# A change to a kernel

A Trainium2 kernel in raw Bass. Each change is traced through the code before it is run; then its result is given, and at the end why.

## The inputs

From the reference program:

~~~python
D_MODEL = 1024
BATCH = 1
SEQ = 1024
DEPTH = 1
CHUNK = 64
Q_BLOCK = 128
EPS = 1e-6
DA_HEADS = 4
DA_HEAD_DIM = 64
DA_V_DIM = 2 * DA_HEAD_DIM
DA_WIDTH = DA_HEADS * DA_V_DIM
ALIBI_MAX = 8.0
RET_HEADS = 4
RET_QK_DIM = 64
RET_V_DIM = 128
RET_WIDTH = RET_HEADS * RET_V_DIM
MIX_WIDTH = DA_WIDTH + RET_WIDTH
DA_Q_COLS = DA_HEADS * 2 * DA_HEAD_DIM
DA_K_COLS = DA_HEADS * 2 * DA_HEAD_DIM
DA_V_COLS = DA_WIDTH
RET_Q_COLS = RET_HEADS * RET_QK_DIM
RET_K_COLS = RET_HEADS * RET_QK_DIM
RET_V_COLS = RET_WIDTH
RET_G_COLS = RET_WIDTH
IN_COLS = DA_Q_COLS + DA_K_COLS + DA_V_COLS + RET_Q_COLS + RET_K_COLS + RET_V_COLS + RET_G_COLS
MOE_GROUPS = 4
MOE_EXPERTS_PER_GROUP = 8
MOE_EXPERTS = MOE_GROUPS * MOE_EXPERTS_PER_GROUP
MOE_TOP_K = 2
MOE_HIDDEN = 512
MOE_BLOCK = 128
N_MIXERS = 4
D_FF = 4 * D_MODEL
RMS_EPS = 1e-6
CONV_KERNEL = 31
SHORT_CONV = 3
FOX_HEADS = 16
FOX_HEAD_DIM = D_MODEL // FOX_HEADS
GLA_HEADS = 4
GLA_DK = D_MODEL // 2
GLA_DV = D_MODEL
def setup_inputs(seed=0):
    out = dict(first_inputs(seed))
    for name, value in second_inputs(seed + 1).items():
        if name != "x":
            out[name + "_2"] = value
    return out
def setup_inputs(seed=0):
    import zlib
    import numpy as np
    out = dict(_drawn_inputs(seed))
    spreads = {}
    factors = {'da_lambda_q2': 8.0,
     'router_group_b': 4.538,
     'router_expert_b': 3.091,
     'a_b_in_2': 4.532,
     'a_ln_b_2': 5.151,
     'a_b_out_2': 3.086}
    for name, (base, spread) in spreads.items():
        noise = np.random.default_rng([zlib.crc32(name.encode()), seed]).standard_normal(out[name].shape)
        drawn = base * np.exp(spread * noise) if base else spread * noise
        out[name] = __import__('jax').numpy.asarray(drawn.astype(out[name].dtype))
    for name, factor in factors.items():
        out[name] = (out[name] * factor).astype(out[name].dtype)
    return out
~~~

## The kernel

This version passes the check below. Parts that the changes do not touch are left out, as marked.

~~~python
import math
from contextlib import ExitStack
import numpy as np
import concourse.bass as bass
from concourse import mybir
F32 = mybir.dt.float32
F16 = mybir.dt.float16
BF16 = mybir.dt.bfloat16
I32 = mybir.dt.int32
ALU = mybir.AluOpType
ACT = mybir.ActivationFunctionType
AX = mybir.AxisListType
P = 128
S = 1024
D = 1024
TT = S // P
KT = D // P
NH = 4
DH = 64
DV = 128
CHUNK = 64
EPS = 1e-6
NE = 32
NG = 4
EG = NE // NG
HID = 512
DFF = 4 * D
TAPS = 31
LAMBDA_INIT = 0.8 - 0.6 * math.exp(-0.3 * 0)
WS = 64.0
IWS = 1.0 / WS
UC = 512
UK = 4
SLOTS = 4
BLK_MAX = NE + 15
NOVER = BLK_MAX - NE
PH = 4
CG = P // PH
MC = S // PH
ND = 9
NCG = D // (P // PH)
WD = ND * P
DENSE_A = 16
def constants():
    p = np.arange(P)
    slopes = 2.0 ** (-8.0 * np.arange(1, NH + 1) / NH)
    lg = np.log1p(-(2.0 ** (-5.0 - np.arange(NH))))
    rel = p[None, :] - p[:, None]
    by_bank = [0, 2, 1, 3]
    dec = np.where(rel[:, None, :] >= 0, np.exp(lg[None, :, None] * np.maximum(rel, 0)[:, None, :]), 0.0) * DH ** -0.5
    dec = dec[:, by_bank]
    kdec = np.repeat(np.exp(lg[None, :] * (P - 1 - p)[:, None]) * DH ** -0.5, DH, axis=1)
    head_of = lambda t: 2 * t + (p // DH)
    qdec = np.stack([np.where((p // DH == h % 2)[:, None], np.exp(lg[h] * (p + 1.0))[None, :], 0.0)
                     for h in range(NH)], axis=1)
    cdec = np.stack([np.repeat(np.exp(lg[head_of(t)] * P)[:, None], DV, axis=1) for t in range(2)], axis=1)
# ... lines 57 to 63 stand in the diff
                     for s in slopes], axis=1)
    half = np.concatenate([np.eye(P), corr.reshape(P, -1), np.triu(np.ones((P, P)), 1), np.ones((P, P))],
                          axis=1).astype(np.float32)
    half = np.ascontiguousarray((half.view(np.uint32) >> 16).astype(np.uint16)).view(np.float32)
    pos_k = np.stack([np.arange(S) - (S - P), np.ones(S)])
    pos_q = np.stack([np.repeat(slopes, P), np.concatenate([-s * p for s in slopes])])
    pos = np.zeros((P, S + NH * P), np.float16)
    pos[0:2] = np.concatenate([pos_k, pos_q], axis=1)
    blk = (p[:, None] // (P // PH) == p[None, :] // (P // PH)).astype(np.float32)
    return {"c_blk": blk, "c_ret": ret.astype(np.float32), "c_misc": misc.astype(np.float32), "c_half": half, "c_pos": pos}
RET_COLS = NH * P + NH * DH + NH * P + 2 * DV
M_ID, M_IO, M_IOB = 0, P, 2 * P
M_REV = M_IOB + BLK_MAX + 1
M_TOK = M_REV + NE
M_EPS = M_TOK + TT
M_ONE = M_EPS + 1
MISC_COLS = M_ONE + P
class Chain:
    def __init__(self, engine, sem, base=0):
        self.engine, self.sem, self.n, self.base = engine, sem, 0, base
    def done(self, instruction):
        self.n += 1
        instruction.then_inc(self.sem, 1)
        self.engine.wait_ge(self.sem, self.base + self.n)
def build(nc, a, out):
    with ExitStack() as ctx:
        def sb(name, cols, dt=F32, rows=P):
            return ctx.enter_context(nc.sbuf_tensor(name, [rows, cols], dt))
        def sem(name):
            return ctx.enter_context(nc.semaphore(name))
        H = sb("resid", TT * D)[:, :].rearrange("p (t d) -> p t d", t=TT)
        XTF = sb("xt", 2 * KT * S // 2)
        XH = XTF[:, 0:4096].bitcast(F16).rearrange("p (k t) -> p k t", k=KT)
        XL = XTF[:, 4096:8192].bitcast(F16).rearrange("p (k t) -> p k t", k=KT)
        stage = sb("stage", SLOTS * UK * UC)
        split = sb("split", SLOTS * 2 * UK * UC, F16)
        AR = sb("arena", 12288)
        xnf = sb("xn", 2 * D)
        xn = xnf[:, :].rearrange("p (b d) -> p b d", b=2)
        junk = sb("junk", D)
        gb = sb("gb", D)
        misc = sb("misc", MISC_COLS)
        halfw = sb("half", 7 * P // 2)
        Z = sb("zone", 2304)
        cols = sb("cols", 512)
        ident = misc[:, M_ID:M_ID + P]
        eps = misc[:, M_EPS:M_EPS + 1]
        half = halfw[:, :].bitcast(BF16)
        identb = half[:, 0:P]
        corr = half[:, P:P + NH * P].rearrange("p (h k) -> p h k", h=NH)
        tri = half[:, 5 * P:6 * P]
        onesb = half[:, 6 * P:7 * P]
        ret = Z[:, 0:RET_COLS]
        decT = ret[:, 0:512].rearrange("p (b c) -> p b c", b=2)
        kdec = ret[:, 512:768]
        qdec = ret[:, 768:1280].rearrange("p (t j c) -> p t j c", t=2, j=2)
        cdec = ret[:, 1280:1536]
        pos = Z[:, RET_COLS:RET_COLS + (S + NH * P) // 2].bitcast(F16)
        pos_k = pos[:, 0:S]
        pos_q = pos[:, S:S + NH * P].rearrange("p (h q) -> p h q", h=NH)
        ss = cols[:, 0:8]
        std = cols[:, 8:16]
        rstd = cols[:, 16:24]
        ss4, std4, rst4 = cols[:, 24:28], cols[:, 28:32], cols[:, 32:36]
        lsum, lexp, neglam = cols[:, 36:38], cols[:, 38:40], cols[:, 40:41]
        c1 = cols[:, 41:42]
        negmax, rows_sum, rows_rec = cols[:, 64:128], cols[:, 128:192], cols[:, 192:256]
        ssA, stdA, rstA = cols[:, 256:288], cols[:, 288:320], cols[:, 320:352]
        subg = cols[:, 384:512]
        wk = cols[:, 64:80].rearrange("p (k t) -> p k t", k=2)
        tok_of = cols[:, 96:96 + BLK_MAX + 1].bitcast(I32)
        idx2 = cols[:, 144:146].bitcast(I32)
        idx = [cols[:, 144 + i:145 + i].bitcast(I32) for i in range(2)]
        dest_of = cols[:, 164:164 + BLK_MAX + 1].bitcast(I32)
        dst = [cols[:, 212 + i:213 + i].bitcast(I32) for i in range(2)]
        over_e = cols[0:1, 146:146 + NOVER + 1].bitcast(I32)
        n_over = cols[0:1, 162:163].bitcast(I32)
# ... lines 141 to 183 left out
        xn_rows = nc.dram_tensor("xn_rows", (S, D), F32, kind="Internal").ap()
        y_rows = nc.dram_tensor("y_rows", (2 * S, D), F32, kind="Internal").ap()
        x2_rows = nc.dram_tensor("x2_rows", (S, D), F32, kind="Internal").ap()
# ... lines 187 to 266 left out
        s_gx = [sem(f"x_gathered{i}") for i in range(2)]
# ... lines 268 to 276 left out
        s_sx = sem("store_index_column")
        s_rows = sem("gather_rows_cleared")
        s_gi = sem("first_gathers_issued")
# ... lines 280 to 287 left out
        s_ys = [sem(f"y_stored{i}") for i in range(2)]
# ... lines 289 to 398 left out
        def xt_hi(act, r, t):
            act.wait_ge(s_tr, TT * r + t + 1)
            dst = xh2(t) if r == 4 else XH[:, :, t * P:(t + 1) * P]
            nc.scalar.activation(dst, tpair(t % 2), ACT.Copy).then_inc(s_xh, 1)
# ... lines 403 to 414 left out
        def chunk_dest(c, ft, tk):
            tok = slice(tk * 512, tk * 512 + 512)
            return [lambda: (QR if ft < 2 else KR)[:, ft % 2, tok], lambda: VR[:, tk, :], lambda: SG[:, tk, :],
                    lambda: (QQ[0][:, ft, tok], ql(ft)[:, tok]), lambda: (KK[0][:, ft, tok], KL0[:, ft, tok]),
# ... lines 419 to 438 left out
        def expert_load(sp, kind, e):
            s0 = {"up": 0, "gate": 2, "down": 4}[kind]
            for i in range(2):
                s = s0 + i
                src = a["w_" + kind][bass.ds(2 * e + i, 1), :, :].rearrange("o p c -> (o p) c")
                if not (isinstance(e, int) and BASE[s] + e == 0):
# ... lines 445 to 447 left out
        def expert_hi(act, s, e):
            act.wait_ge(s_wl[s], 16 * (BASE[s] + 1) + 16 * e)
            if not (isinstance(e, int) and e == 0):
# ... lines 451 to 456 left out
        def expert_product(pe, bank, s0, e, lh, ll, done, between=None):
# ... lines 458 to 543 left out
        def mlp_hi(act, s, c):
            act.wait_ge(s_wl[s], 16 * (RM + 1) + 16 * c)
            if isinstance(c, int) and c == 0:
# ... lines 547 to 578 left out
            off[0] += n
            if len(shape) == 2:
                return v.rearrange("p (a b) -> p a b", a=shape[0])
            if len(shape) == 3:
                return v.rearrange("p (a b c) -> p a b c", a=shape[0], b=shape[1])
            return v
        BIG = 1e38
        rL = work(TT * 36, TT, 36)
        rG, rE = rL[:, :, 0:NG], rL[:, :, NG:NG + NE]
        rgm, rgx = work(TT), work(TT)
        rgo = work(TT * NG, TT, NG)
        rex = work(TT * NG, TT, NG)
        rEm = work(TT * NE, TT, NE)
        rtmp = work(TT * NE, TT, NE)
        roh = [work(TT * NE, TT, NE) for _ in range(2)]
        rm = [work(TT), work(TT)]
        rix = work(2 * TT, 2, TT)
        rde, rgs = work(TT), work(TT)
        rM = work(TT * NE // 2).bitcast(BF16).rearrange("p (t e) -> p t e", t=TT)
        rex_t = work(1)
        rcmp = work(NE)
        rexb = work(P // 2).bitcast(BF16)
        rthr = work(8)
        rrank, rbq, rst_ = work(2 * TT, 2, TT), work(2 * TT, 2, TT), work(2 * TT, 2, TT)
        rblk, rpos, rv = work(2 * TT, 2, TT), work(2 * TT, 2, TT), work(2 * TT, 2, TT)
        rc7 = work(2 * TT * 7, 2 * TT, 7)
        rinc = work(NE)
        rov = work((NOVER + 1) * NE, NOVER + 1, NE)
        rbe = work(NOVER + 1)
        row = work(2 * TT, 2, TT)
        rsec = work(BLK_MAX + 1)
        off[0] = 2700
        rA = work(2 * TT * P // 2).bitcast(F16).rearrange("p (n c) -> p n c", n=2 * TT)
        rB = junk[:, 0:TT * (BLK_MAX + 1)].bitcast(F16).rearrange("p (n c) -> p n c", n=2 * TT)
        def bc(ap, n):
            return ap.unsqueeze(2).to_broadcast([P, ap.shape[1], n])
        def router(dve, ch):
            V_ = nc.vector
            io, iob = misc[:, M_IO:M_IO + P], misc[:, M_IOB:M_IOB + BLK_MAX + 1]
            rev = misc[:, M_REV:M_REV + NE]
            tok = misc[:, M_TOK:M_TOK + TT]
            dve.wait_ge(s_lg, 1)
            ch.done(V_.scalar_tensor_tensor(
                out=rL, in0=PS[:, 0, 0:TT * 36].rearrange("p (t c) -> p t c", t=TT), scalar=IWS,
                in1=rb.unsqueeze(1).to_broadcast([P, TT, 36]), op0=ALU.mult, op1=ALU.add))
            ch.done(V_.tensor_reduce(rgm, rG, AX.X, ALU.max))
            ch.done(V_.tensor_tensor(rex, rG, bc(rgm, NG), ALU.subtract))
            V_.tensor_scalar(rgo, rex, 0.0, None, ALU.is_ge).then_inc(s_rd, 1)
            dve.wait_ge(s_rd, 1)
            ch.done(V_.tensor_tensor(rgo, rgo, rev[:, NE - NG:NE].unsqueeze(1).to_broadcast([P, TT, NG]), ALU.mult))
            ch.done(V_.tensor_reduce(rgx, rgo, AX.X, ALU.max))
            ch.done(V_.tensor_tensor(rgo, rgo, bc(rgx, NG), ALU.is_equal))
            rE4 = [rE[:, :, g * EG:(g + 1) * EG] for g in range(NG)]
            for g in range(NG):
                V_.tensor_tensor(rEm[:, :, g * EG:(g + 1) * EG], rE4[g], bc(rgo[:, :, g], EG), ALU.mult)
            ch.done(V_.tensor_scalar(rtmp[:, :, 0:NG], rgo, BIG, -BIG, ALU.mult, ALU.add))
            for g in range(NG):
                part = rEm[:, :, g * EG:(g + 1) * EG]
                i = V_.tensor_tensor(part, part, bc(rtmp[:, :, g], EG), ALU.add)
            ch.done(i)
            for k in range(2):
                if k:
                    ch.done(V_.scalar_tensor_tensor(out=rEm, in0=roh[0], scalar=-BIG, in1=rEm,
                                                    op0=ALU.mult, op1=ALU.add))
                ch.done(V_.tensor_reduce(rm[k], rEm, AX.X, ALU.max))
                ch.done(V_.tensor_tensor(roh[k], rEm, bc(rm[k], NE), ALU.is_ge))
                ch.done(V_.tensor_tensor(roh[k], roh[k], rev.unsqueeze(1).to_broadcast([P, TT, NE]), ALU.mult))
                ch.done(V_.tensor_reduce(rix[:, k, :], roh[k], AX.X, ALU.max))
                ch.done(V_.tensor_tensor(roh[k], roh[k], bc(rix[:, k, :], NE), ALU.is_equal))
            V_.tensor_tensor(rde, rm[1], rm[0], ALU.subtract).then_inc(s_rd, 1)
            ch.done(V_.tensor_scalar(rix, rix, -1.0, float(NE), ALU.mult, ALU.add))
            V_.tensor_tensor(rM, roh[0], roh[1], ALU.add).then_inc(s_rt, 1)
            dve.wait_ge(s_rx, 2)
            ch.done(V_.tensor_reduce(rgs, rex, AX.X, ALU.add))
            ch.done(V_.tensor_scalar(rm[0], rde, 1.0, None, ALU.add))
            ch.done(V_.tensor_tensor(rgs, rgs, rm[0], ALU.mult))
            ch.done(V_.reciprocal(wk[:, 0, :], rgs))
# ... lines 656 to 662 stand in the diff
            for k in range(2):
# ... lines 664 to 670 stand in the diff
            ch.done(V_.tensor_reduce(rbq.rearrange("p k t -> p (k t)"), rc7, AX.X, ALU.add))
            ch.done(V_.scalar_tensor_tensor(out=rpos, in0=rbq, scalar=-float(P), in1=rrank,
                                            op0=ALU.mult, op1=ALU.add))
            for k in range(2):
                V_.tensor_scalar(row[:, k, :], tok, float(k * S - 2 * S), None, ALU.add)
            dve.wait_ge(s_rp, 2)
            for k in range(2):
                ch.done(V_.tensor_tensor(rtmp, PS[:, 3, 0:NE].unsqueeze(1).to_broadcast([P, TT, NE]), roh[k],
                                         ALU.mult))
                ch.done(V_.tensor_reduce(rst_[:, k, :], rtmp, AX.X, ALU.add))
            ch.done(V_.tensor_copy(rinc, PS[:, 3, NE:2 * NE]))
            ch.done(V_.tensor_tensor(rv, rst_, rbq, ALU.add))
            ch.done(V_.tensor_tensor(rv, rv, rix, ALU.subtract))
            ch.done(V_.tensor_scalar(rblk, rbq, 0.0, None, ALU.is_gt))
            ch.done(V_.scalar_tensor_tensor(out=rv, in0=rv, scalar=float(NE - 1), in1=rblk,
                                            op0=ALU.add, op1=ALU.mult))
            ch.done(V_.tensor_tensor(rblk, rv, rix, ALU.add))
            V_.tensor_tensor(rA, io.unsqueeze(1).to_broadcast([P, 2 * TT, P]),
                             bc(rpos.rearrange("p k t -> p (k t)"), P), ALU.is_equal)
            ch.done(V_.tensor_tensor(rB, iob.unsqueeze(1).to_broadcast([P, 2 * TT, BLK_MAX + 1]),
                                     bc(rblk.rearrange("p k t -> p (k t)"), BLK_MAX + 1), ALU.is_equal))
            for k in range(2):
                i = V_.tensor_tensor(rB[:, k * TT:(k + 1) * TT, :], rB[:, k * TT:(k + 1) * TT, :],
                                     bc(row[:, k, :], BLK_MAX + 1), ALU.mult)
            i.then_inc(s_rt, 1)
            dve.wait_ge(s_rp, 3)
            rows = PS[:, 0, 0:BLK_MAX + 1]
            ch.done(V_.tensor_scalar(rsec, rows, -float(S), -float(S), ALU.is_ge, ALU.mult))
            V_.scalar_tensor_tensor(out=idx2, in0=rows[:, 0:2], scalar=2.0 * S, in1=rsec[:, 0:2],
                                    op0=ALU.add, op1=ALU.add)
            V_.scalar_tensor_tensor(out=tok_of, in0=rows, scalar=2.0 * S, in1=rsec, op0=ALU.add, op1=ALU.add)\
                .then_inc(s_slots, 1)
            V_.tensor_scalar(dest_of, rows, 2.0 * S, None, ALU.add)
            ch.done(V_.tensor_tensor(rov[0:1], rinc[0:1, :].unsqueeze(1).to_broadcast([1, NOVER + 1, NE]),
                                     iob[0:1, 0:NOVER + 1].unsqueeze(2).to_broadcast([1, NOVER + 1, NE]),
                                     ALU.is_le))
            ch.done(V_.tensor_reduce(rbe[0:1, :], rov[0:1], AX.X, ALU.add))
            V_.tensor_scalar(over_e, rbe[0:1, :], float(NE - 1), None, ALU.min)
            V_.tensor_copy(n_over, rinc[0:1, NE - 1:NE]).then_inc(s_slots, 1)
        @block.sync
        def _(sp):
            for t in range(TT):
                sp.dma_start(H[:, t, :], a["x"][t]).then_inc(s_x[t], 16)
                if t == 0:
                    sp.dma_start(misc[:, :], a["c_misc"]).then_inc(s_misc, 16)
                    sp.dma_start(gb[:, :], a["gains"][0:1, :].to_broadcast([P, D])).then_inc(s_gain, 16)
                if t in (1, 2):
                    load_unit(sp, t - 1)
            for n in range(2, 4):
                load_unit(sp, n)
            sp.dma_start(halfw[:, :], a["c_half"]).then_inc(s_const, 16)
            sp.dma_start(ret, a["c_ret"]).then_inc(s_const, 16)
            sp.dma_start(pos, a["c_pos"]).then_inc(s_const, 16)
            sp.dma_start(subg, a["subln_g"].to_broadcast([P, DV])).then_inc(s_const, 16)
            for j in range(4):
                sp.dma_start(lam_in[:, j * DH:(j + 1) * DH], a["lambdas"][j:j + 1, :].to_broadcast([P, DH]))\
                    .then_inc(s_const, 16)
            for n in range(4, DENSE_A):
                load_unit(sp, n)
            for t in range(TT):
                sp.wait_ge(s_tr, TT + t + 1)
                sp.dma_start(H[:, t, :], a["x"][t]).then_inc(s_x[t], 16)
            sp.dma_start(rw, a["router_w"]).then_inc(s_router_w, 16)
            sp.dma_start(rb, a["router_b"].to_broadcast([P, NG + NE])).then_inc(s_router_w, 16)
            sp.dma_start(gb[:, :], a["gains"][1:2, :].to_broadcast([P, D])).then_inc(s_gain, 16)
            expert_load(sp, "gate", 0)
            def body(e, q, first, last):
                expert_load(sp, "up", e)
                if first and q == 0:
                    expert_load(sp, "down", e)
                if not (last and q):
                    expert_load(sp, "gate", e + 1)
                if not (first and q == 0):
                    expert_load(sp, "down", e)
            pairs(body, sp)
            def over(j):
                e = sp.value_load(over_e[:, bass.ds(j, 1)], min_val=0, max_val=NE - 1)
                sp.wait_ge(s_wh[4], NE)
                sp.wait_ge(s_wo[4], NE)
                for u in range(6):
                    w = a[("w_gate", "w_up", "w_down")[u // 2]]
                    sp.dma_start(wO, w[bass.ds(2 * e + u % 2, 1), :, :].rearrange("o p c -> (o p) c"))\
                        .then_inc(s_ow, 16)
                    sp.wait_ge(s_ou, 6 * j + u + 1)
                sp.sem_inc(s_seen, 1)
# ... lines 756 to 763 left out
            for t in range(TT):
                if t >= 4:
                    sp.wait_ge(s_cmb, 2 * (t - 3))
                for k in range(2):
                    sp.dma_start(YG[t % 4][k], y_rows[k * S + t * P:k * S + (t + 1) * P, :]).then_inc(s_yg[t % 4], 16)
# ... lines 769 to 773 left out
            for m in range(SLOTS, 8):
                load_b(sp, m)
            sp.wait_ge(s_xn, 4 * TT)
            sp.dma_start(bo, a["gains"][5:6, :].to_broadcast([P, D])).then_inc(s_bo, 16)
            def phased(k):
                sp.wait_ge(s_cu, gated_done(k))
                for q in range(PH):
                    for s in range(PH):
                        sp.dma_start(U4[CG * s:CG * s + CG, PH * k + q, :], UN[k][CG * q:CG * q + CG, s, :])                            .then_inc(s_rb[k], 16)
            for k in range(4):
                phased(k)
            for m in range(8, 12):
                load_b(sp, m)
            for k in range(4, KT):
                phased(k)
            sp.wait_ge(s_x2s, 16 * TT)
            x2_phase = x2_rows.rearrange("(h p r) d -> r h p d", h=2, r=PH)
            for k in range(KT):
                sp.wait_ge(s_cl, k + 1)
                rows_back(sp, k, range(2), s_rb[k])
                sp.dma_start(H[:, k, :], x2_phase[k // 2, k % 2]).then_inc(s_x[k], 16)
            sp.dma_start(gb[:, :], a["gains"][4:5, :].to_broadcast([P, D])).then_inc(s_gain, 16)
            def body(c, last):
                for s in range(SLOTS):
                    sp.wait_ge(s_wh[s], RM + c)
                    sp.wait_ge(s_wo[s], RM + c)
                    src = a["w_mlp"][bass.ds(SLOTS * c + s, 1), :, :].rearrange("o p c -> (o p) c")
                    sp.dma_start(wstage(s), src).then_inc(s_wl[s], 16)
            mlp_chunks(sp, body)
            out_phase = out.rearrange("(h p r) d -> r h p d", h=2, r=PH)
            for t in range(TT):
                for n in range(2):
                    j = 8 + 2 * t + n
                    sp.wait_ge(s_free[j % 4], G_MLP + 6 * (NC - 1) + j // 4 + 1)
                sp.dma_start(out_phase[t // 2, t % 2], H[:, t, :]).then_inc(s_out, 16)
            sp.wait_ge(s_out, 16 * TT)
        @block.gpsimd
        def _(pool):
            nc.gpsimd.memset(zero, 0.0).then_inc(s_zero, 1)
            for b in range(4):
                pool.wait_ge(s_free[b], 8)
            pool.dma_start(QQ[1][high, :, :], QQ[0][high, :, :]).then_inc(s_mv, 16)
            for h in range(NH):
                pool.dma_start(QQ[1][low, h, :], ql(h)[high, :]).then_inc(s_mv, 16)
            pool.wait_ge(s_mv, 16 * 5)
            for h in range(NH):
                pool.dma_start(QQ[0][high, h, :], ql(h)[low, :]).then_inc(s_mv, 16)
            for b in range(4):
                pool.wait_ge(s_free[b], 10)
            for half in (low, high):
                pool.dma_start(KK[1][half, :, :], KK[0][high, :, :]).then_inc(s_mv, 16)
                for h in range(NH):
                    pool.dma_start(kl(1, h)[half, :], KL0[high, h, :]).then_inc(s_mv, 16)
            pool.wait_ge(s_mv, 16 * 19)
            pool.dma_start(KK[0][high, :, :], KK[0][low, :, :]).then_inc(s_mv, 16)
            pool.dma_start(KL0[high, :, :], KL0[low, :, :]).then_inc(s_mv, 16)
            for i in range(2):
                n = 14 + i
                pool.wait_ge(s_wh[n % SLOTS], n // SLOTS + 1)
                nc.gpsimd.tensor_scalar(wstage(n % SLOTS), wstage(n % SLOTS), WS, None, ALU.mult).then_inc(s_sc, 1)
                pool.wait_ge(s_sc, i + 1)
                nc.gpsimd.tensor_tensor(wlo(n % SLOTS), wstage(n % SLOTS), whi(n % SLOTS), ALU.subtract)\
                    .then_inc(s_wo[n % SLOTS], 1)
            for t in range(TT):
                pool.wait_ge(s_xn, 2 * TT + t + 1)
                pool.dma_start(xn_rows[t * P:(t + 1) * P, :], xn[:, t % 2, :]).then_inc(s_xs[t % 2], 16)
            for i in range(2):
                pool.wait_ge(s_xs[i], 16 * TT // 2)
            pool.wait_ge(s_lg, 1)
            nc.gpsimd.memset(XTF[:, 0:2048], 0.0).then_inc(s_rows, 1)
            pool.wait_ge(s_rows, 1)
            pool.wait_ge(s_slots, 1)
            pool.wait_ge(s_tr, 3 * TT)
            def gather(e, q):
                if not (isinstance(e, int) and e < 2):
                    nc.gpsimd.tensor_copy(idx[q], tok_of[:, bass.ds(e, 1)]).then_inc(s_ix, 1)
                    pool.wait_ge(s_ix, e - 1)
# ... lines 851 to 869 stand in the diff
            gather(2, 0)
            def body(e, q, first, last):
                if not last:
                    pool.wait_ge(s_xt, e + 2)
                    gather(e + 3, 1 - q)
                if not (first and q == 0):
                    store(e - 1, 1 - q)
            pairs(body, pool)
            store(NE - 1, 1)
            for i in range(2):
                pool.wait_ge(s_ys[i], 16 * NE // 2)
            pool.wait_ge(s_gx[0], 16 * (NE // 2 + 1))
            def over(j):
                nc.gpsimd.tensor_copy(idx[0], tok_of[:, bass.ds(j + NE, 1)]).then_inc(s_oix, 1)
                pool.wait_ge(s_oix, j + 1)
                pool.sem_inc(s_seen, 1)
                pool.indirect_dma_start(out=XO, out_offset=None, in_=xn_rows,
                                        in_offset=bass.IndirectOffsetOnAxis(ap=idx[0], axis=0),
                                        bounds_check=S - 1, oob_is_err=False).then_inc(s_ox, 16)
                pool.wait_ge(s_oy, j + 1)
                nc.gpsimd.tensor_copy(dst[0], dest_of[:, bass.ds(j + NE, 1)]).then_inc(s_sx, 1)
                pool.wait_ge(s_sx, j + NE + 1)
                pool.sem_inc(s_seen, 1)
                pool.indirect_dma_start(out=y_rows, out_offset=bass.IndirectOffsetOnAxis(ap=dst[0], axis=0),
                                        in_=y[0], in_offset=None,
                                        bounds_check=2 * S - 1, oob_is_err=False).then_inc(s_oys, 16)
                pool.wait_ge(s_oys, 16 * j + 16)
                pool.sem_inc(s_seen, 1)
            overflow(pool, over)
            pool.sem_inc(s_moe, 1)
            for n in range(NCG):
                if n == 0:
                    pool.wait_ge(s_x2, 1)
                if n >= 2:
                    pool.wait_ge(s_cwo, n - 1)
                pool.dma_start(wst[n % 2], a["conv_taps"][n]).then_inc(s_cw[n % 2], 16)
            for k in range(KT):
                pool.wait_ge(s_cl, k + 1)
                if k >= 2:
                    pool.wait_ge(s_zp[k % 2], 16 * PH * 2 * (k // 2))
                rows_back(pool, k, range(2, PH), s_zp[k % 2])
        @block.scalar
        def _(act):
            ch = Chain(act, s_act)
            act.wait_ge(s_zero, 1)
            ch.done(nc.scalar.activation(std[:, 0:1], zero[:, 0:1], ACT.Sqrt))
            act.wait_ge(s_misc, 16)
            for t in range(TT + 1):
                if t < TT:
                    act.wait_ge(s_x[t], 16)
                    norm_stats(act, ch, t)
                if t:
                    xt_hi(act, 0, t - 1)
                if t in SPLIT_AT:
                    split_hi(act, SPLIT_AT.index(t))
            def chunk(c):
                for g, ft, tk in chunk_groups(c):
                    if c == 2:
                        act.wait_ge(s_full[g % 4], g // 4 + 1)
                        if tk >= 2:
                            act.wait_ge(s_free[(g - 2) % 4], (g - 2) // 4 + 1)
                        nc.scalar.activation(xn[:, 0, (tk % 2) * 512:(tk % 2) * 512 + 512], PS[:, g % 4, :],
                                             ACT.Sigmoid, scale=IWS).then_inc(s_sig, 1)
                    elif c in (3, 4):
                        act.wait_ge(s_full[g % 4], g // 4 + 1)
                        nc.scalar.activation(chunk_dest(c, ft, tk)[0], PS[:, g % 4, :], ACT.Copy,
                                             scale=CHUNK_SCALE[c]).then_inc(s_qk, 1)
                    elif g % 2 == 0:
                        act.wait_ge(s_full[g % 4], g // 4 + 1)
                        nc.scalar.activation(chunk_dest(c, ft, tk), PS[:, g % 4, :], ACT.Copy,
                                             scale=CHUNK_SCALE[c]).then_inc(s_free[g % 4], 1)
                if c != 2:
                    for n in (2 * c + 4, 2 * c + 5):
                        split_hi(act, n)
            for c in range(3):
                chunk(c)
                if c == 0:
# ... lines 947 to 1024 left out
            def body(e, q, first, last):
# ... lines 1026 to 1042 left out
                if not (first):
                    act.wait_ge(s_ys[q], 8 * e if q == 0 else 8 * (e - 1))
# ... lines 1045 to 1052 left out
            def over(j):
# ... lines 1054 to 1060 left out
                act.wait_ge(s_ys[0], 16 * NE // 2)
                nc.scalar.activation(y[0], PT[:, 2:4, :].rearrange("p b c -> p (b c)"), ACT.Copy).then_inc(s_oy, 1)
                act.wait_ge(s_oys, 16 * j + 16)
                act.sem_inc(s_seen, 1)
# ... lines 1065 to 1166 left out
        def _(dve):
# ... lines 1168 to 1237 left out
                        out=H[:, n, 512 + h * DV:512 + (h + 1) * DV], in0=PT[:, 2 + n % 2, hs],
                        scalar=rst4[:, h:h + 1], in1=SG[:, n, hs], op0=ALU.mult, op1=ALU.mult)
                i.then_inc(s_rmix, 1)
            for n in range(TT + 1):
                if n < TT:
                    masked(n)
                if n:
                    update(n - 1)
                    mix(n - 1)
            for n in (8, 9):
                split_lo(dve, n)
            for c in range(3, 6):
                chunk(c)
            def row_max(b, m):
                W = P * (BLOCKS[b][1] + 1)
                dve.wait_ge(s_as, 2 * b + m + 1)
                nc.vector.tensor_reduce(negmax[:, 2 * b + m:2 * b + m + 1], SC(m)[:, 0:W], AX.X, ALU.max,
                                        negate=True).then_inc(s_amx, 1)
            def subtract_map(q):
                W = P * (BLOCKS[q][1] + 1)
                dve.wait_ge(s_ae, 2 * q + 2)
                ch.done(nc.vector.reciprocal(rows_rec[:, 2 * q:2 * q + 2], rows_sum[:, 2 * q:2 * q + 2]))
                ch.done(nc.vector.tensor_scalar(c1, rows_sum[:, 2 * q:2 * q + 1], rows_rec[:, 2 * q + 1:2 * q + 2],
                                                neglam, ALU.mult, ALU.mult))
                p0, p1 = PB(q, 0)[:, 0:W], PB(q, 1)[:, 0:W]
                nc.vector.scalar_tensor_tensor(out=p0, in0=p1, scalar=c1, in1=p0,
                                               op0=ALU.mult, op1=ALU.add).then_inc(s_aa, 1)
            def late_evac(q):
                i = BLOCKS[q][1]
                if i >= 4:
                    dve.wait_ge(s_at, q + 1)
                    if q >= 2:
                        dve.wait_ge(s_ao, q - 1)
                    nc.vector.tensor_copy(aT(q % 2)[:, 4:i + 1, :], tpair(0)[:, 4:i + 1, :]).then_inc(s_aed, 1)
            for b in range(NB + 2):
                if b < NB:
                    row_max(b, 0)
                if 1 <= b <= NB:
                    subtract_map(b - 1)
                if b < NB:
                    row_max(b, 1)
                if b >= 2:
                    late_evac(b - 2)
            dve.wait_ge(s_std, TT + 1)
            ch.done(nc.vector.reciprocal(rstA, stdA))
            dve.wait_ge(s_rmix, TT)
            for t in range(TT + 1):
                if t < TT:
                    xn_wait(dve, 1, t)
                    for h in range(NH):
                        hs = slice(h * DV, (h + 1) * DV)
                        i = nc.vector.scalar_tensor_tensor(
                            out=xn[:, t % 2, hs], in0=H[:, t, hs], scalar=rstA[:, h * TT + t:h * TT + t + 1],
                            in1=subg, op0=ALU.mult, op1=ALU.mult)
                    i.then_inc(s_xn, 1)
                if t:
                    xt_lo(dve, 1, t - 1)
            dve.wait_ge(s_router_w, 32)
            ch.done(nc.vector.tensor_scalar(rwh, rw, WS, None, ALU.mult))
            nc.vector.scalar_tensor_tensor(out=rwl, in0=rw, scalar=WS, in1=rwh, op0=ALU.mult, op1=ALU.subtract)\
                .then_inc(s_rws, 1)
            dve.wait_ge(s_gain, 32)
            for t in range(TT + 2):
                if t < TT:
                    dve.wait_ge(s_x[t], 32)
                    for c in range(2):
                        g = 48 + 2 * t + c
                        dve.wait_ge(s_full[g % 4], g // 4 + 1)
                        nc.vector.scalar_tensor_tensor(out=H[:, t, c * 512:c * 512 + 512], in0=PS[:, g % 4, :],
                                                       scalar=IWS, in1=H[:, t, c * 512:c * 512 + 512],
                                                       op0=ALU.mult, op1=ALU.add).then_inc(s_free[g % 4], 1)
                if 1 <= t <= TT:
                    if t >= 3:
                        dve.wait_ge(s_xs[(t - 1) % 2], 16 * ((t - 1) // 2))
                    norm_scale(dve, ch, 2, t - 1, TT + 1 + t)
                if t >= 2:
                    xt_lo(dve, 2, t - 2)
# ... lines 1315 to 1321 stand in the diff
                dve.wait_ge(s_xeh, e + 1)
                nc.vector.tensor_tensor(xel[q], tpair(0), xeh[q], ALU.subtract).then_inc(s_xel, 1)
            for q in range(2):
                xe_lo(q, q)
            expert_lo(dve, 4, 0)
            for i in range(2):
                expert_lo(dve, 2 + i, 1)
            def body(e, q, first, last):
                dve.wait_ge(s_u, e + 1)
                dve.wait_ge(s_t, e + 1)
                if not (first and q == 0):
                    dve.wait_ge(s_ht, e)
                nc.vector.scalar_tensor_tensor(out=hbuf, in0=PS[:, 2, :], scalar=IWS, in1=tbuf,
                                               op0=ALU.mult, op1=ALU.mult).then_inc(s_h, 1)
                expert_lo(dve, 5, e)
                if not (last and q):
                    expert_lo(dve, 0, e + 1)
                dve.wait_ge(s_hh, e + 1)
                nc.vector.tensor_tensor(hTl, PS[:, 3, :].rearrange("p (k t) -> p k t", k=4), hTh, ALU.subtract)\
                    .then_inc(s_hl, 1)
                if not (last and q):
                    expert_lo(dve, 1, e + 1)
                if not last:
                    xe_lo(e + 2, q)
                    for s in (2, 3):
                        expert_lo(dve, s, e + 2)
                if not (last and q):
                    expert_lo(dve, 4, e + 1)
            pairs(body, dve)
            def over(j):
                dve.wait_ge(s_os, j + 1)
                nc.vector.tensor_tensor(sO, PS[:, 0, :], sO, ALU.mult).then_inc(s_og, 1)
                dve.wait_ge(s_og, j + 1)
                dve.wait_ge(s_ou, 6 * j + 4)
                nc.vector.tensor_tensor(hO, PS[:, 1, :], sO, ALU.mult).then_inc(s_oh, 1)
            overflow(dve, over)
            for m in range(SLOTS):
                lo_b(dve, m)
            dve.wait_ge(s_gain, 64)
            for t in range(TT + 3):
                if t < TT:
                    dve.wait_ge(s_yg[t % 4], 32 * (t // 4 + 1))
                    for k in range(2):
                        nc.vector.scalar_tensor_tensor(out=H[:, t, :], in0=YG[t % 4][k], scalar=wk[:, k, t:t + 1],
                                                       in1=H[:, t, :], op0=ALU.mult, op1=ALU.add).then_inc(s_cmb, 1)
                        dve.wait_ge(s_cmb, 2 * t + k + 1)
                if 1 <= t <= TT:
                    u = t - 1
                    dve.wait_ge(s_std, 2 * TT + 1 + first_dev(u))
                    ch.done(nc.vector.reciprocal(rstd[:, u:u + 1], std[:, u:u + 1]))
                    nc.vector.scalar_tensor_tensor(out=H[:, u, :], in0=H[:, u, :], scalar=rstd[:, u:u + 1],
                                                   in1=gb[:, :], op0=ALU.mult, op1=ALU.mult).then_inc(s_x2, 1)
                if 2 <= t <= TT + 1:
                    u = t - 2
                    dve.wait_ge(s_std, 2 * TT + 1 + second_dev(u))
                    ch.done(nc.vector.reciprocal(rstd[:, u:u + 1], std[:, u:u + 1]))
                    xn_wait(dve, 3, u)
                    nc.vector.scalar_tensor_tensor(out=xn[:, u % 2, :], in0=H[:, u, :], scalar=rstd[:, u:u + 1],
                                                   in1=gm, op0=ALU.mult, op1=ALU.mult).then_inc(s_xn, 1)
                if t >= 3:
                    xt_lo(dve, 3, t - 3)
            dve.wait_ge(s_tab, 32)
            ch.done(nc.vector.tensor_scalar(b64, b_in[:, 0:8], WS, None, ALU.mult))
            def taps_lo(n):
                dve.wait_ge(s_cwh, n + 1)
                if n >= 3:
                    dve.wait_ge(s_cf, n - 2)
                nc.vector.scalar_tensor_tensor(out=wcl[n % 3], in0=wst[n % 2], scalar=WS, in1=wch[n % 3],
                                               op0=ALU.mult, op1=ALU.subtract).then_inc(s_cwo, 1)
            def gated(p):
                k, th = GATED[p]
                g = 64 + 2 * p
                dve.wait_ge(s_free[g % 4], g // 4 + 1)
                dve.wait_ge(s_full[(g + 1) % 4], (g + 1) // 4 + 1)
                nc.vector.scalar_tensor_tensor(out=ub[p % 2], in0=tokens_by_phase(g + 1), scalar=b64[:, k:k + 1],
                                               in1=ub[p % 2], op0=ALU.add, op1=ALU.mult)\
                    .then_inc(s_free[(g + 1) % 4], 1)
# ... lines 1399 to 1506 left out
        def _(pe):
# ... lines 1508 to 1586 left out
            def att_scores(b, m):
# ... lines 1588 to 1592 left out
                for c0 in range(0, W, 512):
# ... lines 1594 to 1598 left out
                    j = nc.tensor.matmul(o, pos_q[:, h, :], pos_k[:, S - W + c0:S - W + c0 + n],
# ... lines 1600 to 1671 left out
            for n in range(2 * TT):
                i = nc.tensor.matmul(PS[:, 0, 0:BLK_MAX + 1], rA[:, n, :], rB[:, n, :],
                                     start=n == 0, stop=n == 2 * TT - 1)
            i.then_inc(s_rp, 1)
            def x_transposes(e, q):
                pe.wait_ge(s_gx[q], 16 * (e // 2 + 1) if isinstance(e, int) else 8 * (e - q) + 16)
                if not (isinstance(e, int) and e == 0):
# ... lines 1679 to 1842 left out
def by_phase(v):
    return np.tile(v.reshape(NCG, P // PH).T, (PH, 1))
def taps_layout(w):
    c = np.arange(P // PH)
    u = w.reshape(TAPS, NCG, P // PH)
    t = np.zeros((NCG, PH, P // PH, ND, PH, P // PH), w.dtype)
# ... lines 1849 to 1855 left out
def expert_layout(w):
    return np.concatenate([unit_layout(v) for v in w])
def kernel(**inputs):
    import concourse.bacc as _bacc
    from concourse.bass_utils import run_bass_kernel_spmd as _run
    f = {k: np.ascontiguousarray(v) for k, v in inputs.items()}
# ... lines 1862 to 1865 left out
    w_a = np.concatenate([w_in[2 * c:2 * c + 2] for c in order] + [unit_layout(f["w_out"][0])])
    arrays = {
        "x": f["x"].reshape(TT, P, D),
        "gains": np.concatenate([f["attn_norm_g"], f["ffn_norm_g"], f["final_norm_g"][None], f["mix_norm_2"],
                                 f["mlp_norm_2"], f["a_b_out_2"]]),
        "lambdas": np.concatenate([f["da_lambda_q1"], f["da_lambda_k1"], f["da_lambda_q2"], f["da_lambda_k2"]]),
        "subln_g": f["da_subln_g"],
        "w_dense_a": w_a,
        "router_w": np.concatenate([f["router_group_w"][0], f["router_expert_w"][0]], axis=1)
        .reshape(KT, P, NG + NE).transpose(1, 0, 2).reshape(P, -1),
        "router_b": np.concatenate([f["router_group_b"], f["router_expert_b"]], axis=1),
        "conv_tables": np.concatenate([by_channel(f["a_b_in_2"]), by_phase(f["a_conv_b_2"]),
                                       by_phase(f["a_ln_g_2"]), by_phase(f["a_ln_b_2"])], axis=1),
        "conv_taps": taps_layout(f["a_conv_w_2"][0]),
        "w_dense_b": np.concatenate([w_ai[4:6], w_ai[0:2], w_ai[6:8], w_ai[2:4], unit_layout(f["a_w_out_2"][0])]),
        "w_mlp": np.concatenate([unit_layout(f["mlp_w1_2"][0]).reshape(NCH, 2, P, UK * UC),
# ... lines 1882 to 1890 left out
    for name, value in arrays.items():
        value = np.ascontiguousarray(value)
# ... lines 1893 to 1895 left out
    out = nc.dram_tensor("out_0", (S, D), F32, kind="ExternalOutput").ap()
    build(nc, aps, out)
    r = _run(nc, [sent], core_ids=[0])
    return r.results[0]["out_0"].reshape(1, S, D)
~~~

## The check

Each version is built for the chip and then run in the instruction-level simulator with its race detector on. The run must end, and the outputs must be finite and agree with the reference within bounds. A version can fail by a data race, a semaphore race, a deadlock, NaN or inf, wrong values, a read of memory that it has not written, or a refusal by the build. The simulator fills memory that was never written with NaN and refuses most reads of bytes that still belong to an earlier tile. The race detector takes semaphore waits and drains, with what follows from them, as order. Queue order serves between TensorE's matmuls and transposes, except in the row-tile case below; on another engine it does not order a compute instruction's write after an earlier compute instruction's read, whatever the distance. It also counts as data races, when nothing orders them, two engines on one PSUM bank and 32-partition quadrant, reads included; two matmuls from different row tiles of one tiling mode into one bank and quadrant; and two Pool instructions in which different Q7 cores both read or both write the same 16 partitions, the cores being counted from each operand's start partition. A wait on an engine's compute instruction covers its earlier compute instructions. Most reads of SBUF or PSUM bytes last written under another tensor's name are refused, padding included.

## Change 1, to the kernel above

~~~diff
--- before.py
+++ after.py
@@ -57,7 +57,8 @@
     ret = np.concatenate([dec.reshape(P, -1), kdec, qdec.reshape(P, -1), cdec.reshape(P, -1)], axis=1)
     ar = lambda n: np.tile(np.arange(n, dtype=np.float64), (P, 1))
     tok = np.arange(TT)[None, :] * P + p[:, None]
-    misc = np.concatenate([np.eye(P), ar(P), ar(BLK_MAX + 1), NE - ar(NE), tok,
+    rank = (p // 32 % 2 * 4 + p % 4) * 16 + p // 64 * 8 + p // 4 % 8
+    misc = np.concatenate([np.eye(P), np.tile(rank.astype(np.float64), (P, 1)), ar(BLK_MAX + 1), NE - ar(NE), tok,
                            np.full((P, 1), EPS), np.ones((P, P))], axis=1)
     k, q = p[None, :], p[:, None]
     corr = np.stack([np.where(k // CHUNK > q // CHUNK, -1e30, np.where(k > q, -2.0 * s * (k - q), 0.0))
@@ -656,7 +657,7 @@
             ch.done(V_.tensor_tensor(wk[:, 1, :], wk[:, 0, :], rde, ALU.mult))
             dve.wait_ge(s_rp, 1)
             ch.done(V_.tensor_copy(rex_t[0:NE, :], PS[0:NE, 2, 0:1]))
-            ch.done(V_.tensor_scalar(rcmp[0:NE, 0:7], io[0:NE, 1:8], float(P), rex_t[0:NE, :], ALU.mult, ALU.is_lt))
+            ch.done(V_.tensor_scalar(rcmp[0:NE, 0:7], iob[0:NE, 1:8], float(P), rex_t[0:NE, :], ALU.mult, ALU.is_lt))
             ch.done(V_.tensor_reduce(rex_t[0:NE, :], rcmp[0:NE, 0:7], AX.X, ALU.add))
             V_.tensor_scalar(rexb[0:NE, :], misc[0:NE, M_ONE:M_ONE + P], rex_t[0:NE, :], None, ALU.mult)\
                 .then_inc(s_rt, 1)
@@ -664,7 +665,7 @@
                 ch.done(V_.tensor_tensor(rtmp, PS[:, 1, 0:TT * NE].rearrange("p (t e) -> p t e", t=TT), roh[k],
                                          ALU.mult))
                 ch.done(V_.tensor_reduce(rrank[:, k, :], rtmp, AX.X, ALU.add))
-            ch.done(V_.tensor_scalar(rthr[:, 0:7], io[:, 1:8], float(P), None, ALU.mult))
+            ch.done(V_.tensor_scalar(rthr[:, 0:7], iob[:, 1:8], float(P), None, ALU.mult))
             rank = rrank.rearrange("p k t -> p (k t)")
             ch.done(V_.tensor_tensor(rc7, bc(rank, 7), rthr[:, 0:7].unsqueeze(1).to_broadcast([P, 2 * TT, 7]),
                                      ALU.is_ge))
@@ -851,19 +852,21 @@
                     pool.sem_inc(s_seen, 1)
                 pool.indirect_dma_start(out=XG[q], out_offset=None, in_=xn_rows,
                                         in_offset=bass.IndirectOffsetOnAxis(ap=idx[q], axis=0),
-                                        bounds_check=S - 1, oob_is_err=False).then_inc(s_gx[q], 16)
+                                        bounds_check=S - 1, oob_is_err=False,
+                                        engine_sem=s_gi).then_inc(s_gx[q], 16)
             def store(e, q):
+                if not (isinstance(e, int) and e < 2):
+                    pool.wait_ge(s_ys[q], 8 * e if q == 0 else 8 * (e - 1))
+                nc.gpsimd.tensor_copy(dst[q], dest_of[:, bass.ds(e, 1)]).then_inc(s_sx, 1)
+                pool.wait_ge(s_sx, e + 1)
                 pool.wait_ge(s_y[0], e + 1)
                 pool.wait_ge(s_y[1], e + 1)
-                nc.gpsimd.tensor_copy(dst[q], dest_of[:, bass.ds(e, 1)]).then_inc(s_sx, 1)
-                pool.wait_ge(s_sx, e + 1)
                 pool.sem_inc(s_seen, 1)
                 pool.indirect_dma_start(out=y_rows, out_offset=bass.IndirectOffsetOnAxis(ap=dst[q], axis=0),
                                         in_=y[q], in_offset=None,
                                         bounds_check=2 * S - 1, oob_is_err=False).then_inc(s_ys[q], 16)
             gather(0, 0)
             gather(1, 1)
-            pool.sem_inc(s_gi, 1)
             pool.wait_ge(s_slots, 2)
             pool.wait_ge(s_xt, 1)
             pool.wait_ge(s_gx[0], 16)
@@ -1315,7 +1318,7 @@
             for i in range(2):
                 expert_lo(dve, 2 + i, 0)
             router(dve, ch)
-            dve.wait_ge(s_gi, 1)
+            dve.wait_ge(s_gi, 2)
             for i in range(2):
                 expert_lo(dve, i, 0)
             def xe_lo(e, q):
~~~

### Trace

1. The hunks, in the diff's order.
- Hunk 1: the `M_IO` columns of `misc` hold `rank`, a map of 0..127, in place of `ar(P)`. It touches `io`, and through it `rA` and the slot layout of `tok_of`, `dest_of`, `idx2`.
- Hunk 2: `rcmp[0:NE, 0:7]` is built from `iob[0:NE, 1:8]` in place of `io`.
- Hunk 3: `rthr[:, 0:7]` is built from `iob[:, 1:8]` in place of `io`.
- Hunk 4: the gather into `XG[q]` gains `engine_sem=s_gi`. In `store` a wait on `s_ys[q]` is added for e ≥ 2, and the `dst[q]` copy with its `s_sx` wait moves above the `s_y` waits. `pool.sem_inc(s_gi, 1)` is removed.
- Hunk 5: DVE waits for `s_gi` ≥ 2 in place of ≥ 1.

2. Is `rank` a permutation? Its four terms are 64·(p//32%2), 16·(p%4), 8·(p//64) and p//4%8. These take p's bit 5, bits 1:0, bit 6 and bits 4:2, and place them in disjoint output bits 6, 5:4, 3 and 2:0. Samples: p=0→0, p=1→16, p=4→1, p=32→64, p=64→8, p=127→64+48+8+7=127. The map is a bijection. `np.tile(rank, (P, 1))` is [128,128], so `MISC_COLS` holds.

3. Does the new layout stay consistent? `rA` is `is_equal(io, rpos)`, so a token at position r lands in the partition p with rank[p]=r. `rows = PS[:, 0, 0:48]` sums `rA.T @ rB`, one token per (partition, block). `idx2`, `tok_of` and `dest_of` all come from the same `rows`, partition by partition. Gather and scatter therefore use the same partition for a token. An empty slot has rows=0, `rsec`=-S, so `tok_of`=1024 > S-1 and `dest_of`=2048 > 2S-1, both dropped by `bounds_check`. Previously the empty slots were the last partitions. They are now scattered, and the same two bounds drop them. The `memset(XTF[:, 0:2048])` spans all 128 partitions. The definition of `XG` is left out.

4. Hunks 2 and 3 values. `iob` is `ar(BLK_MAX + 1)`, 48 columns, so `iob[:, 1:8]` is 1..7, the values `io[:, 1:8]` held before. It is fp32 in SBUF, written by the `c_misc` DMA under the name `misc`. In hunk 2 both `iob[0:NE]` and `rex_t[0:NE]` start at partition 0. The thresholds stay 128..896. The only other printed reader of `io` is the `rA` line. Lines left out may hold further users of `M_IO`; none is printed.

5. Increments of `s_gi`. In the passing version there is one increment, after `gather(0, 0)` and `gather(1, 1)`. Now the argument sits inside `gather`, so every call carries it. The calls are `gather(0,0)`, `gather(1,1)`, `gather(2,0)`, then `gather(e+3, 1-q)` in the loop. The wait `s_gx[0] ≥ 16*(NE//2+1)` = 272 means 17 gathers on q=0 (e = 0, 2, …, 32). The q=1 calls are experts 1..31, 16 in all. The total is 33 calls. What `engine_sem` adds per call and when, the Trainium skill does not say. The new wait of 2 fits one per call on the Pool engine.

6. Can different increments meet `dve.wait_ge(s_gi, 2)`? Taking one per call, the first two come from `gather(0,0)` and `gather(1,1)`. The third comes from `gather(2,0)`, which stands behind `pool.wait_ge(s_xt, 1)` and `pool.wait_ge(s_gx[0], 16)`. The second of these holds until gather 0 has fully landed. `s_xt` belongs to the PE's `x_transposes(0, 0)`, which waits on `s_gx[0]`; its increment line is left out. All increments come from one engine's instructions, like the many `s_act` counts of `Chain`. The count of 2 could be filled without gather 1 only if gather 2's increment overtook it. The DMA page warns that DMA completions are not FIFO, but that concerns the `s_gx` completion counts, which are unchanged. For the engine-side signal the PSUM page states that the GpSimd queue is strict FIFO. The suspicion stays open only as far as `engine_sem` is undescribed.

7. What does that wait guard, and can it hang? After it DVE runs `expert_lo(dve, i, 0)` for slots 0 and 1, gated by weight semaphores in lines left out. `idx2` was written by DVE before the `s_slots` increment, and Pool waits `s_slots ≥ 1` before the gathers. Gathers 0 and 1 need `s_lg`, `s_rows`, `s_slots ≥ 1` and `s_tr ≥ 24`, none produced by DVE after the wait. If each call adds at least one, the value 2 is reached without a cycle.

8. The `dst[q]` copy, write after read. The earlier reader is the scatter of store(e-2, q), whose completion adds 16 to `s_ys[q]`. Calls: the body at (e, q) runs `store(e-1, 1-q)`, so the parity matches the expert.
- store(0,0) and store(1,1): no earlier scatter on that column, so a wait of 0 or none suffices.
- store(2,0): waits 8·2=16, one scatter on q=0 (expert 0).
- store(3,1): waits 8·2=16, expert 1.
- store(16,0): waits 128 = 8 scatters, experts 0..14.
- store(30,0): waits 240 = 15 scatters.
- store(31,1): waits 8·30=240 = 15 scatters, experts 1..29.

Each value equals every scatter issued so far on that semaphore, so the overwrite comes after the last read of `dst[q]`. This replaces the order formerly carried through `s_y` from ACT's `wait_ge(s_ys[q], …)`.

9. If `pairs` passes e as a loop expression in the first trip, store(0,0) at e=1 is either an int below 2 or a wait for 0. store(1,1) gives 8·0=0. No value goes negative, since store(-1) is excluded by `not (first and q == 0)`. The form `8 * e if q == 0 else 8 * (e - 1)` is a Python branch on the static q.

10. Is the new wait ambiguous on `s_ys[q]`? The next increment after the waited value comes from this same store's scatter, issued after the wait. Only one scatter per q is ever in flight, so no later scatter can fill the count. It cannot hang either: scatter e-2 was already issued by Pool and needs nothing further.

11. Neighbours of the moved copy. It reads `dest_of`, written by DVE before the `n_over` copy that raises `s_slots` to 2. `pool.wait_ge(s_slots, 2)` precedes every store, and a wait on an engine's compute instruction covers the engine's earlier compute instructions. The previous Pool compute instruction is the `idx` copy in `gather`, closed by `wait_ge(s_ix, e - 1)`. The copy itself is closed by `wait_ge(s_sx, e + 1)`: store e makes increment e+1, reaching 32 at store 31, which matches `j + NE + 1` in `over`. The scatter still reads `y[q]` after both `s_y` waits.

12. Tail. `over` overwrites `dst[0]` after `wait_ge(s_ys[i], 256)`, and `idx[0]` after `s_gx[0] ≥ 272`; both are unchanged. Space is unchanged.

13. Weighing. The permutation is a bijection used alike by gather and scatter, and the thresholds keep their values. No printed line shows a certain fault. The riskiest new access is the early write of `dst[q]`, closed by `pool.wait_ge(s_ys[q], 8 * e if q == 0 else 8 * (e - 1))`. The residual risks are a semaphore race on `s_gi` from the 31 later increments, and a refusal or hang from `engine_sem`. The forecast is a pass.

Verdict before the run: it passes the check (chance of passing: 70 in 100).

### Result

The version passed the check. It also gave the right result on a Trainium2 chip.

## Why change 1 passed

A near version failed with a data race:

~~~text
RaceCondition: Single-core race (core 0)
WRITE(cols) without proper synchronization with prior op READ(cols) that updates y_stored0 to 16, but this WRITE only waited on y_stored0 >= 0.
Prior Instruction I-851 :  PL DMACopy out=[dt.float32@y_rows_set:[[1024, 2048], [1, 1024]]] in=[dt.float32@arena_set+8192:[[12288, 128], [1, 1024]], dt.int32@cols_set+212:[[512, 128], [1, 1]], R[Pool_val_2047_849]] queue=qPoolDynamic mode=Copy oob_is_err=False cce_op=AluOpType.bypass single_packet=False ant_dge_precooked=False  update:S[y_stored0]+=16
[cut]
~~~

From that version to this one:

~~~diff
--- before.py
+++ after.py
@@ -856,4 +856,6 @@
                                         engine_sem=s_gi).then_inc(s_gx[q], 16)
             def store(e, q):
+                if not (isinstance(e, int) and e < 2):
+                    pool.wait_ge(s_ys[q], 8 * e if q == 0 else 8 * (e - 1))
                 nc.gpsimd.tensor_copy(dst[q], dest_of[:, bass.ds(e, 1)]).then_inc(s_sx, 1)
                 pool.wait_ge(s_sx, e + 1)
~~~

The weak place is the write of `dst[q]` in `store`. The change moved `nc.gpsimd.tensor_copy(dst[q], ...)` above the waits on `s_y[0]` and `s_y[1]`. In the earlier kernel those waits likely protected it, through ACT's `act.wait_ge(s_ys[q], ...)`; the `s_y` increments are left out. The scatter issued two stores earlier reads `dst[q]` as its index column.

The rule comes from the message: a Pool compute write to an index column must come after the semaphore update of the earlier indirect DMA that reads that column. The Trainium skill, "DMA: Bandwidth & Descriptors", states that only the full increment of 16 marks a DMA as landed.

The near version lacks `pool.wait_ge(s_ys[q], 8 * e if q == 0 else 8 * (e - 1))`. Its message names I-851, a DMA into `y_rows` reading `cols_set+212`, which is `dst[0]`, with update `y_stored0` to 16: the scatter of `store(0, 0)`. The racing write to `cols` waited only for 0; it is likely the copy in `store(2, 0)`. The added line waits there for 8·2 = 16. At `store(31, 1)` it waits 8·30 = 240, all 15 earlier scatters on that semaphore, so no other count can meet it.

Elsewhere, `rank` is a bijection of 0..127 shared by gather and scatter, and `iob[:, 1:8]` keeps the thresholds 128..896. The near version on a chip: not run.

The trace in hindsight. Step 8 decided it: its counts (16, 16, 128, 240, 240) hold, and the near version's message asks for exactly the 16 of `store(2, 0)`. Step 11 is inexact in one sentence: the last pair runs no gather, so before `store(29, 1)`, `store(30, 0)` and `store(31, 1)` the previous Pool compute instruction is the `dst` copy of the store before, closed by its own `s_sx` wait. Nothing turns on it.

Steps 5 to 7 rested on a guess, one increment of `s_gi` per gather from `engine_sem`, and on the left-out `s_xt` increment. The pass settles that the build accepts it, that `dve.wait_ge(s_gi, 2)` is met, and that the detector reports no race on `s_gi`; it does not show when the increment fires. Step 3 lacked the definition of `XG`, step 4 any left-out users of `M_IO`, step 9 `pairs`. Step 8's earlier order through `s_y` rested on left-out increments. Correct values, in the simulator and on the chip, settle steps 3 and 4.

To carry over. When the copy that fills an indirect DMA's index column is moved above existing waits, find the earlier DMA that reads that column and check that a wait for its full completion count still precedes the copy.
